# A change to a kernel

A Trainium2 kernel in Tile for eight cores. Each change is traced through the code before it is run; then its result is given, and at the end why.

## The inputs

From the reference program:

~~~python
D_MODEL = 1024
BATCH = 1
SEQ = 1024
DEPTH = 1
CHUNK = 64
HEAD_DIM = 64
RWKV_WIDTH = D_MODEL // 2
ATT_WIDTH = D_MODEL - RWKV_WIDTH
MIX_WIDTH = RWKV_WIDTH + ATT_WIDTH
RWKV_HEADS = RWKV_WIDTH // HEAD_DIM
ATT_HEADS = ATT_WIDTH // HEAD_DIM
KV_HEADS = 2
GROUP = ATT_HEADS // KV_HEADS
KV_WIDTH = KV_HEADS * HEAD_DIM
WINDOW = 128
WINDOW_CHUNKS = WINDOW // CHUNK
DECAY_LORA = 32
ICLR_LORA = 32
VALUE_LORA = 32
GATE_LORA = 96
D_FF = 2816
CONV_WIDTH = 3
N_ATT_COLS = ATT_WIDTH + 2 * KV_WIDTH
N_RWKV_COLS0 = 3 * RWKV_WIDTH + DECAY_LORA + ICLR_LORA + GATE_LORA
N_RWKV_COLS = N_RWKV_COLS0 + VALUE_LORA
N_IN0 = N_ATT_COLS + N_RWKV_COLS0
N_IN = N_ATT_COLS + N_RWKV_COLS
RMS_EPS = 1e-6
LNX_EPS = 64e-5
NEG_INF = -1e30
kernel_name = "hybrid_rwkv7_swa_sink_convffn_adaln"
~~~

The reference program's inputs, by name, type and shape, before any split over the cores:

~~~text
x: bfloat16 [1, 1024, 1024]
c: bfloat16 [1, 1024]
ada_w: bfloat16 [1, 1024, 6144]
ada_b: bfloat16 [1, 6144]
norm_mix_g: bfloat16 [1, 1024]
norm_ffn_g: bfloat16 [1, 1024]
w_in0: bfloat16 [1024, 2464]
w_in: bfloat16 [0, 1024, 2496]
shift_mu0: bfloat16 [1696]
shift_mu: bfloat16 [0, 1728]
rwkv_w0: bfloat16 [1, 512]
rwkv_w_up: bfloat16 [1, 32, 512]
rwkv_a0: bfloat16 [1, 512]
rwkv_a_up: bfloat16 [1, 32, 512]
rwkv_v0: bfloat16 [0, 512]
rwkv_v_up: bfloat16 [0, 32, 512]
rwkv_g_up: bfloat16 [1, 96, 512]
rwkv_k_k: bfloat16 [1, 512]
rwkv_k_a: bfloat16 [1, 512]
rwkv_r_k: bfloat16 [1, 8, 64]
rwkv_lnx_g: bfloat16 [1, 512]
rwkv_lnx_b: bfloat16 [1, 512]
attn_q_gain: bfloat16 [1, 64]
attn_k_gain: bfloat16 [1, 64]
attn_sinks: bfloat16 [1, 8]
w_out: bfloat16 [1, 1024, 1024]
ffn_w_up: bfloat16 [1, 1024, 5632]
ffn_conv_w: bfloat16 [1, 3, 5632]
ffn_conv_b: bfloat16 [1, 5632]
ffn_w_down: bfloat16 [1, 2816, 1024]
~~~

## The kernel

This version passes the check below. Parts that the changes do not touch are left out, as marked.

~~~python
import math
import ml_dtypes
import numpy as np
import concourse.bass as bass
import concourse.tile as tile
from concourse import mybir
from concourse.libnrt import logical_to_physical_core_id
from concourse.replica_groups import PhysicalAddress, get_dma_mask_from_physical
BF = mybir.dt.bfloat16
F32 = mybir.dt.float32
U8 = mybir.dt.uint8
ACT = mybir.ActivationFunctionType
OP = mybir.AluOpType
GROUPS = [list(range(8))]
E05 = math.exp(-0.5)
REF = 32.0 * E05
NEG = -1e30
def input_shard_spec():
    s = ("core_a", "core_b", "hbm")
    return {
        "x": (None, s, None),
        "ada_w": (None, None, s),
# ... lines 23 to 54 left out
def kernel(tc, ins, outs):
    nc = tc.nc
    V, A, G, T, SP = nc.vector, nc.scalar, nc.gpsimd, nc.tensor, nc.sync
# ... lines 58 to 66 left out
    with es:
        keep = es.enter_context(tc.sbuf_pool(name="keep", bufs=1))
        wp = es.enter_context(tc.sbuf_pool(name="wp", bufs=1))
        ps = es.enter_context(tc.psum_pool(name="ps", bufs=4))
        def after(a, b, kind=mybir.DependencyClass.Sync):
            tc.add_manual_dep(a.ins, b.ins.name, mybir.DependencyInfo(kind, mybir.DependencyReason.DATA), reason="order")
        NOSYNC = mybir.DependencyClass.NoSync
        def bank(dt=F32):
            return ps.tile([128, 512 if dt == F32 else 1024], dt, name="b", tag="b")
        def abank(dt=F32):
            return ps.tile([128, 512 if dt == F32 else 1024], dt, name="a", tag="a", bufs=2)
        def cbank(dt=F32):
            return ps.tile([128, 512 if dt == F32 else 1024], dt, name="c", tag="c", bufs=1)
        def gbank(dt=F32):
            return ps.tile([128, 512 if dt == F32 else 1024], dt, name="g", tag="g", bufs=1)
        p1 = tc.sbuf_pool(name="p1", bufs=1)
        p1p = p1.__enter__()
        pe = tc.sbuf_pool(name="pe", bufs=1, side="right")
        pep = pe.__enter__()
        adaw = pep.tile([128, 8, 768], BF, name="adaw")
        wr = pep.tile([128, 8, 3, 64], BF, name="wr")
        xall = pep.tile([128, 4, 8, 256], BF, name="xall")
        xs = pep.tile([128, 1024], BF, name="xs")
        xsT = pep.tile([128, 8, 128], BF, name="xsT")
        junk = pep.tile([128, 1024], BF, name="junk")
        wl = pep.tile([128, 8, 160], BF, name="wl")
        hown = pep.tile([128, 8, 192], BF, name="hown")
        wa = pep.tile([128, 8, 768], BF, name="wa")
        hT = pep.tile([128, 8, 1088], BF, name="hT")
        xo = p1p.tile([128, 1024], BF, name="xo")
        SP.dma_start(out=xo[:], in_=x[0])
        A.preload_act_table_set("natural_log_exp_and_others")
        crow = p1p.tile([16, 128], BF, name="crow")
        A.dma_start(out=crow[0:8, :], in_=ins["c"][0, :].rearrange("(k p) -> k p", p=128))
        A.dma_start(out=crow[8:16, :], in_=ins["norm_mix_g"][0, :].rearrange("(k p) -> k p", p=128))
        adav = ins["ada_w"][0].rearrange("(k p) n -> p k n", p=128)
        cons = keep.tile([128, 576], BF, name="cons")
        A.dma_start(out=cons[:], in_=cst_d[:])
        adab = p1p.tile([6, 128], BF, name="adab")
        A.dma_start(out=adab[:], in_=ins["ada_b"][0, :].rearrange("(j p) -> j p", p=128))
# ... lines 107 to 110 left out
        def load_wr(m):
            return SP.dma_start(out=wr[:, :, m, :], in_=wv[:, :, bass.ds(pid * 64 + (768 + 512 * m), 64)])
        load_wr(1)
        NR = 8
        prow = p1p.tile([NR, 128], BF, name="prow")
        V.memset(prow[:], 0.0)
        def dup(eng, row, ap, prow=prow):
            return eng.dma_start(out=prow[row:row + 1, :].rearrange("o (t c) -> o t c", t=2),
                          in_=ap.unsqueeze(0).unsqueeze(0).to_broadcast([1, 2, 64]))
        mu = ins["shift_mu0"]
        R_W0, R_A0, R_KK, R_MR, R_MK, R_MV, R_ML, R_MG = range(8)
        R_KA, R_RK, R_LG, R_LB, R_QG, R_KG = range(6)
        prow2 = p1p.tile([6, 128], BF, name="prow2")
        G.dma_start(out=prow[R_MR:R_MR + 3, :].rearrange("m (t c) -> m t c", t=2),
                    in_=mu[0:1536].rearrange("(m c) -> m c", m=3)[:, bass.ds(pid * 64, 64)].unsqueeze(1).to_broadcast([3, 2, 64]))
        dup(G, R_ML, mu[1536:1600])
        G.dma_start(out=prow[R_MG:R_MG + 1, 0:96], in_=mu[1600:1696].unsqueeze(0))
        for r, src in ((R_KA, ins["rwkv_k_a"][0, :]), (R_RK, ins["rwkv_r_k"][0, 0, :]), (R_LG, ins["rwkv_lnx_g"][0, :]),
                       (R_LB, ins["rwkv_lnx_b"][0, :]), (R_QG, ins["attn_q_gain"][0, :]), (R_KG, ins["attn_k_gain"][0, :])):
            dup(SP, r, src, prow2)
        lup = p1p.tile([128, 2, 64], BF, name="lup")
        V.memset(lup[0:64], 0.0)
        G.dma_start(out=lup[0:32, 0, :], in_=ins["rwkv_w_up"][0])
        G.dma_start(out=lup[32:64, 1, :], in_=ins["rwkv_a_up"][0])
        dup(G, R_W0, ins["rwkv_w0"][0, :])
        dup(G, R_A0, ins["rwkv_a0"][0, :])
        dup(G, R_KK, ins["rwkv_k_k"][0, :])
        ident = cons[:, 0:128]
        oblk = cons[:, 128:256]
        cmat = cons[:, 256:384]
        ones = cons[:, 384:512]
        i64 = cons[:, 512:576]
        ident32 = keep.tile([128, 128], F32, name="ident32")
        V.tensor_copy(out=ident32[:], in_=ident)
        refp = keep.tile([128, 5], F32, name="refp")
        for i, val in enumerate((REF, -REF, 64e-5, 1e-6, 1.0)):
            G.memset(refp[:, i:i + 1], val)
        wb = cbank()
        def warm(n, behind=None):
            for i in range(n):
                t = T.matmul(wb[:], ident, cons[:, 0:512], start=True, stop=True)
                if behind is not None and i == 0:
                    after(t, behind, NOSYNC)
            return t
        pb = abank(BF)
        T.transpose(pb[:, 0:16], crow[:], ident[0:16, 0:16])
        cT = keep.tile([128, 16], F32, name="cT")
        V.tensor_copy(out=cT[:], in_=pb[:, 0:16])
        cth = p1p.tile([128, 8], F32, name="cth")
        A.activation(out=cth[:], in_=cT[:, 0:8], func=ACT.Exp, scale=-1.0)
        V.tensor_scalar(out=cth[:], in0=cth[:], scalar1=1.0, scalar2=None, op0=OP.add)
        V.reciprocal(out=cth[:], in_=cth[:])
        csil = p1p.tile([128, 8], BF, name="csil")
        V.tensor_tensor(out=csil[:], in0=cth[:], in1=cT[:, 0:8], op=OP.mult)
        ss = p1p.tile([128, 1], F32, name="ss")
        A.activation(out=junk[:], in_=xo[:], func=ACT.Square, accum_out=ss[:])
        A.activation(out=ss[:], in_=ss[:], func=ACT.Ln, scale=1.0 / 1024, bias=refp[:, 3:4])
        rst_i = A.activation(out=ss[:], in_=ss[:], func=ACT.Exp, scale=-0.5)
        V.tensor_scalar(out=xs[:], in0=xo[:], scalar1=ss[:, 0:1], scalar2=None, op0=OP.mult)
        pt = bank(BF)
        for k in range(8):
            T.transpose(pt[:, 128 * k:128 * k + 128], xs[:, 128 * k:128 * k + 128], ident)
        V.tensor_copy(out=xsT[:], in_=pt[:].rearrange("p (k t) -> p k t", k=8))
        xoT = keep.tile([128, 8, 130], F32, name="xoT")
        pt = bank(BF)
        for k in range(8):
            xol = T.transpose(pt[:, 128 * k:128 * k + 128], xo[:, 128 * k:128 * k + 128], ident)
        A.copy(out=xoT[:, :, 2:130], in_=pt[:].rearrange("p (k t) -> p k t", k=8))
        pa = abank()
        for j in range(6):
            for k in range(8):
                t_ = T.matmul(pa[:, j:j + 1], adaw[:, k, 128 * j:128 * j + 128], csil[:, k:k + 1],
                              start=(k == 0), stop=(k == 7))
                after(t_, xol, NOSYNC)
        m6 = p1p.tile([128, 6], F32, name="m6")
        V.tensor_copy(out=m6[:], in_=pa[:, 0:6])
        pa2 = abank()
        w1_ = warm(7, T.transpose(pa2[0:6, 0:128], m6[:], ident32[:]))
        m6r = keep.tile([6, 128], F32, name="m6r")
        m6i = V.tensor_tensor(out=m6r[:], in0=pa2[0:6, 0:128], in1=adab[:], op=OP.add)
        pp = abank(BF)
        after(T.transpose(pp[:, 0:NR], prow[:], ident[0:NR, 0:NR]), w1_, NOSYNC)
        prm = keep.tile([128, 32], F32, name="prm")
        V.tensor_copy(out=prm[:, 0:NR], in_=pp[:, 0:NR])
        def P(i):
            return prm[:, i:i + 1]
        V.tensor_scalar(out=prm[:, 16:21], in0=prm[:, R_MR:R_MG + 1], scalar1=-1.0, scalar2=1.0, op0=OP.mult, op1=OP.add)
        M1 = {R_MR: 16, R_MK: 17, R_MV: 18, R_ML: 19, R_MG: 20}
        V.tensor_scalar(out=prm[:, 21:23], in0=prm[:, R_W0:R_A0 + 1], scalar1=0.5, scalar2=None, op0=OP.mult)
        HW0, HA0 = P(21), P(22)
        mall = keep.tile([48, 128], F32, name="mall")
        with tc.collective(replica_groups=GROUPS, shared_outs=[mall[:], xall[:]], sems=5) as cc:
            def gather(q):
                return cc.remote_dma_broadcast_einops(xall[:, q], xsT[:, 2 * q:2 * q + 2, :].rearrange("p k t -> p (k t)"),
                                                      remote_sem=cc.sems[q], repeat="R p f -> S p R f")
# ... lines 206 to 215 left out
        mod = keep.tile([128, 48], F32, name="mod")
        modi = V.tensor_copy(out=mod[:], in_=pm[:, 0:48])
        SH1, SC1, G1, SH2, SC2, G2 = [mod[:, 8 * s:8 * s + 8] for s in range(6)]
        gs1 = keep.tile([128, 8], F32, name="gs1")
        V.scalar_tensor_tensor(out=gs1[:], in0=SC1, scalar=1.0, in1=cT[:, 8:16], op0=OP.add, op1=OP.mult)
        G.memset(hT[:, :, 0:64], 0.0)
        htm = []
        for k in range(8):
            o = hT[:, k, 64:1088].rearrange("p (r t) -> p r t", r=8)
            i = xall[:, k // 2, :, 128 * (k % 2):128 * (k % 2) + 128]
            if k in (3, 5):
                A.activation(out=o, in_=i, func=ACT.Identity, scale=gs1[:, k:k + 1], bias=SH1[:, k:k + 1])
            else:
                htm.append(V.tensor_scalar(out=o, in0=i, scalar1=gs1[:, k:k + 1], scalar2=SH1[:, k:k + 1],
                                           op0=OP.mult, op1=OP.add))
        late = [load_wr(0), load_wr(2)]
        msk = p1p.tile([128, 1024], U8, name="msk")
        late.append(SP.dma_start(out=msk[:], in_=msk_d[:]))
        late.append(SP.dma_start(out=wa[:], in_=wv[:, :, 0:768]))
        late.append(SP.dma_start(out=wl[:, :, 64:160], in_=wv[:, :, 2368:2464]))
        gup = p1p.tile([96, 64], BF, name="gup")
        late.append(SP.dma_start(out=gup[:], in_=ins["rwkv_g_up"][0]))
        amk = p1p.tile([128, 192], BF, name="amk")
        late.append(SP.dma_start(out=amk[:], in_=am_d[bass.ds(pid, 1), :, :].rearrange("o p c -> p (o c)")))
        snk = p1p.tile([128, 8], BF, name="snk")
        late.append(SP.dma_start(out=snk[:], in_=ins["attn_sinks"][0, :].partition_broadcast(128)))
        wout = wp.tile([128, 8, 1024], BF, name="wout")
        late.append(SP.dma_start(out=wout[:], in_=ins["w_out"][0].rearrange("(k p) n -> p k n", p=128)))
        flg = keep.tile([128, 1], F32, name="flg")
        late.append(SP.dma_start(out=flg[:], in_=fl_d[bass.ds(pid, 1), :, :].rearrange("o p c -> p (o c)")))
        cw = ins["ffn_conv_w"]
        frow = keep.tile([128, 2, 128], BF, name="frow")
        V.memset(frow[:], 0.0)
        late.append(SP.dma_start(out=frow[0:44, 0, :], in_=ins["ffn_conv_b"][0, :].rearrange("(f p) -> f p", p=128)))
        late.append(SP.dma_start(out=frow[64:108, 0, :], in_=cw[0, 0, :].rearrange("(f p) -> f p", p=128)))
        late.append(SP.dma_start(out=frow[0:44, 1, :], in_=cw[0, 1, :].rearrange("(f p) -> f p", p=128)))
        late.append(SP.dma_start(out=frow[64:108, 1, :], in_=cw[0, 2, :].rearrange("(f p) -> f p", p=128)))
        g2row = keep.tile([8, 128], BF, name="g2row")
        late.append(SP.dma_start(out=g2row[:], in_=ins["norm_ffn_g"][0, :].rearrange("(k p) -> k p", p=128)))
        for d in late:
            after(d, modi)
        tanh_set = A.preload_act_table_set("exp_and_others")
        after(tanh_set, rst_i, NOSYNC)
        after(V.tensor_copy(out=lup[64:128], in_=lup[0:64]), htm[0], NOSYNC)
        def proj(w_of_k, b, ks, behind=None):
            for k in ks:
                for h in range(2):
                    pl_ = T.matmul(b[64 * h:64 * h + 64, :], w_of_k(k), hT[:, k, 64 + 512 * h:576 + 512 * h],
                                   start=(k == 0), stop=(k == 7))
                    if behind:
                        after(pl_, behind, NOSYNC)
            return pl_
        blkr = (bank(), bank(), bank())
        wlkr = (wl[:, :, 0:64], wr[:, :, 1, :], wr[:, :, 0, :])
        for n, ks in ((0, (0, 1)), (1, (0, 1)), (0, (2, 3)), (1, (2, 3)), (0, (4, 5)), (0, (6, 7)), (1, (4, 5, 6, 7)), (2, range(5))):
            prl = proj(lambda k: wlkr[n][:, k, :], blkr[n], ks)
        vbank = cbank()
        last = [None]
        def shift(b, mi, dt=BF):
            st = p1p.tile([128, 514], BF, name=f"st{mi}", tag="st", bufs=2)
            sti = A.activation(out=st[:, 1:513], in_=b[:], func=ACT.Copy, scale=P(mi))
            if mi == R_MV:
                after(sti, pti, NOSYNC)
            V.memset(st[0:64, 0:1], 0.0)
            V.tensor_copy(out=st[64:128, 0:1], in_=st[0:64, 512:513])
            p = p1p.tile([128, 512], dt, name=f"p{mi}")
            if mi == R_MV:
                return b, st, p
            last[0] = V.scalar_tensor_tensor(out=p[:], in0=b[:], scalar=P(M1[mi]), in1=st[:, 0:512], op0=OP.mult, op1=OP.add)
            return p
        pl = shift(blkr[0], R_ML)
        th = p1p.tile([128, 512], BF, name="th")
# ... lines 288 to 290 left out
        def lora(wi, src):
            b = abank()
            for h in (0, 64):
                lol = T.matmul(b[h:h + 64, :], lup[h:h + 64, wi, :], src[h:h + 64, :], start=True, stop=True)
                after(lol, prl, NOSYNC)
            return b, lol
        pw, _ = lora(0, th)
        pal, lol = lora(1, pl)
        prl = proj(lambda k: wr[:, k, 0, :], blkr[2], (5, 6, 7), lol)
        kkr = p1p.tile([128, 512], BF, name="kkr")
        V.tensor_scalar(out=kkr[:], in0=pk[:], scalar1=P(R_KK), scalar2=None, op0=OP.mult)
        ksq = p1p.tile([128, 512], BF, name="ksq")
        G.tensor_tensor(out=ksq[:], in0=kkr[:], in1=kkr[:], op=OP.mult)
        pn = bank()
        pnl = T.matmul(pn[:], oblk, ksq[:], start=True, stop=True)
        after(pnl, prl, NOSYNC)
        pr = shift(blkr[2], R_MR)
        pp2 = abank(BF)
        after(T.transpose(pp2[:, 0:6], prow2[:], ident[0:6, 0:6]), prl, NOSYNC)
        prm2 = keep.tile([128, 16], F32, name="prm2")
        after(V.tensor_copy(out=prm2[:, 0:6], in_=pp2[:, 0:6]), pki, NOSYNC)
        def P2(i):
            return prm2[:, i:i + 1]
        V.tensor_scalar(out=prm2[:, 8:9], in0=P2(R_KA), scalar1=0.5, scalar2=None, op0=OP.mult)
        V.tensor_scalar(out=prm2[:, 9:10], in0=P2(R_KA), scalar1=-0.5, scalar2=1.0, op0=OP.mult, op1=OP.add)
        V.scalar_tensor_tensor(out=prm2[:, 10:11], in0=P2(R_QG), scalar=0.125, in1=P2(R_KG), op0=OP.mult, op1=OP.mult)
        HKA, FKA = P2(8), P2(9)
        pvl_ = proj(lambda k: wr[:, k, 2, :], vbank, range(8), pnl)
        tw = p1p.tile([128, 512], F32, name="tw", tag="f0", bufs=1)
        twi = A.activation(out=tw[:], in_=pw[:], func=ACT.Tanh, scale=0.5, bias=HW0)
        V.tensor_scalar(out=tw[:], in0=tw[:], scalar1=-0.5 * E05, scalar2=-0.5 * E05, op0=OP.mult, op1=OP.add)
        ta = p1p.tile([128, 512], BF, name="ta")
        tai = A.activation(out=ta[:], in_=pal[:], func=ACT.Tanh, scale=0.5, bias=HA0)
        rset = p1p.tile([128, 512], BF, name="rset")
        V.memset(rset[:], 1.0)
        V.memset(rset[:].rearrange("p (c t) -> p c t", c=8)[:, :, 0:1], 0.0)
        cum = p1p.tile([128, 512], F32, name="cum", tag="f1", bufs=1)
        V.tensor_tensor_scan(out=cum[:], data0=rset[:], data1=tw[:], initial=0.0, op0=OP.mult, op1=OP.add)
        Pt = p1p.tile([128, 8, 68], BF, name="Pt")
        G.memset(Pt[:, :, 3:4], math.exp(REF))
        cum8 = cum[:].rearrange("p (c t) -> p c t", c=8)
        Pc = p1p.tile([128, 8], F32, name="Pc")
        iP = p1p.tile([128, 512], BF, name="iP")
        log_set = A.preload_act_table_set("natural_log_exp_and_others")
        rn = p1p.tile([128, 512], F32, name="rn", tag="f2", bufs=1)
        lni = A.activation(out=rn[:], in_=pn[:], func=ACT.Ln)
        A.activation(out=iP[:], in_=cum[:], func=ACT.Exp, scale=-1.0, bias=refp[:, 1:2])
        A.activation(out=rn[:], in_=rn[:], func=ACT.Exp, scale=-1.0)
        A.activation(out=Pt[:, :, 4:68], in_=cum8, func=ACT.Exp, bias=refp[:, 0:1])
        pti = A.activation(out=Pc[:], in_=cum8[:, :, 63], func=ACT.Exp)
        for t in (thi, twi, tai):
            after(log_set, t, NOSYNC)
        after(lni, log_set, NOSYNC)
        pvb, pvs, pv = shift(vbank, R_MV)
        AR = p1p.tile([128, 2, 512], BF, name="AR")
        s8 = lambda t: t[:].rearrange("p (c t) -> p c t", c=8)
        nega = p1p.tile([128, 512], BF, name="nega")
        V.tensor_scalar(out=nega[:], in0=ta[:], scalar1=-0.5, scalar2=-0.5, op0=OP.mult, op1=OP.add)
        bt = p1p.tile([128, 512], BF, name="bt")
        V.tensor_tensor(out=nega[:], in0=nega[:], in1=kkr[:], op=OP.mult)
        V.tensor_tensor(out=nega[:], in0=nega[:], in1=iP[:], op=OP.mult)
        V.tensor_tensor(out=AR[:, 0, :].rearrange("p (c t) -> p c t", c=8), in0=s8(kkr), in1=Pt[:, :, 3:67], op=OP.mult)
        V.scalar_tensor_tensor(out=bt[:], in0=rn[:], scalar=1e24, in1=nega[:], op0=OP.min, op1=OP.mult)
        V.tensor_tensor(out=AR[:, 1, :].rearrange("p (c t) -> p c t", c=8), in0=s8(pr), in1=Pt[:, :, 4:68], op=OP.mult)
        k2 = p1p.tile([128, 512], BF, name="k2")
        ta2 = p1p.tile([128, 512], BF, name="ta2")
        G.tensor_scalar(out=ta2[:], in0=ta[:], scalar1=HKA, scalar2=FKA, op0=OP.mult, op1=OP.add)
        G.tensor_tensor(out=k2[:], in0=pk[:], in1=ta2[:], op=OP.mult)
        kt = p1p.tile([128, 512], BF, name="kt")
        kti = G.tensor_tensor(out=kt[:], in0=k2[:], in1=iP[:], op=OP.mult)
        rk = p1p.tile([128, 512], BF, name="rk")
        after(G.tensor_tensor(out=rk[:], in0=pr[:], in1=k2[:], op=OP.mult), kti, NOSYNC)
        G.tensor_scalar(out=rk[:], in0=rk[:], scalar1=P2(R_RK), scalar2=None, op0=OP.mult)
        V.tensor_copy(out=hown[:], in_=hT[:, :, bass.ds(pid * 128, 192)])
        bq = abank()
        for a in range(4):
            for k in range(8):
                ql_ = T.matmul(bq[:, 128 * a:128 * a + 128], wa[:, k, 128 * a:128 * a + 128],
                               hown[:, k, 64:192], start=(k == 0), stop=(k == 7))
                after(ql_, pvl_, NOSYNC)
        Q = [slice(0, 64), slice(64, 128)]
        GB = p1p.tile([128, 8, 2, 64], BF, name="GB")
        GK = p1p.tile([128, 8, 2, 64], BF, name="GK")
        M0 = p1p.tile([128, 8, 64], BF, name="M0")
        for t in (GB, GK, M0):
            V.memset(t[:], 0.0)
        mk1 = msk[:, 0:512].rearrange("p (c t) -> p c t", c=4)
        mk2 = msk[:, 512:1024].rearrange("p (c t) -> p c t", c=8)
# ... lines 379 to 382 left out
        mk14 = msk[:, 0:512].rearrange("p (c a t) -> p c a t", c=4, a=2)
        bm = [bank(), bank()]
        bs = [bank(), bank()]
        for h in range(2):
            for _, cl, e in hsubs(h):
                T.matmul(bm[h][Q[e], 64 * cl:64 * cl + 64], AR[Q[h], 0, tsl(cl, e)], bt[Q[h], tsl(cl, e)], start=True, stop=True)
            for _, cl, e in hsubs(h):
                matl = T.matmul(bs[h][Q[e], 128 * cl:128 * cl + 128], bt[Q[h], tsl(cl, e)], AR[Q[h], :, tsl(cl, e)],
                         start=True, stop=True)
            V.copy_predicated(out=M0[:, 4 * h:4 * h + 4, :], mask=mk2[:, 0:4, :],
                              data=bm[h][:, 0:256].rearrange("p (c t) -> p c t", c=4))
            gbi = V.copy_predicated(out=GB[:, 4 * h:4 * h + 4, 0, :], mask=mk14[:, :, 0, :],
                              data=bs[h][:].rearrange("p (c a t) -> p c a t", c=4, a=2)[:, :, 0, :])
        bkv = abank()
        for k in range(8):
            kvl_ = T.matmul(bkv[:, 0:192], wa[:, k, 512:640], hown[:, k, :], start=(k == 0), stop=(k == 7))
            after(kvl_, matl, NOSYNC)
        MR = p1p.tile([128, 8, 3, 64], BF, name="MR", tag="MR", bufs=2)
        pin = lambda a, b: (after(a, b, NOSYNC), a)[1]
        inv0 = V.tensor_tensor(out=MR[:, :, 2, :], in0=GB[:, :, 0, :], in1=i64.unsqueeze(1).to_broadcast([128, 8, 64]), op=OP.add)
        sql = []
        def square(h, m, mt, dst, both=True):
            b = bank()
            for _, cl, e in hsubs(h):
                c = 4 * h + cl
                q_ = T.matmul(b[Q[e], 128 * cl:128 * cl + 64], mt(Q[e], c), m(Q[e], c), start=True, stop=True)
                if both:
                    T.matmul(b[Q[e], 128 * cl + 64:128 * cl + 128], m(Q[e], c), mt(Q[e], c), start=True, stop=True)
            ev = A.copy if h == 0 else V.tensor_copy
            n_ = 2 if both else 1
            sql.append(q_)
            return ev(out=dst[:, 4 * h:4 * h + 4, 0:n_, :], in_=b[:].rearrange("p (c a t) -> p c a t", c=4, a=2)[:, :, 0:n_, :])
        mev = [square(h, lambda q, c: M0[q, c, :], lambda q, c: GB[q, c, 0, :], MR) for h in range(2)]
        pin(inv0, mev[1])
        after(V.scalar_tensor_tensor(out=pv[:], in0=pvb[:], scalar=P(M1[R_MV]), in1=pvs[:, 0:512], op0=OP.mult, op1=OP.add), gbi, NOSYNC)
        def incl(vb):
            for h in range(2):
                pin(V.copy_predicated(out=GB[:, 4 * h:4 * h + 4, 1, :], mask=mk14[:, :, 1, :],
                                  data=bs[h][:].rearrange("p (c a t) -> p c a t", c=4, a=2)[:, :, 1, :]), vb)
        TM = p1p.tile([128, 8, 3, 64], BF, name="TM")
        X = p1p.tile([128, 8, 128], BF, name="X")
        def time_major(h, pb_, ab):
            b = cbank(BF)
            for cl in range(4):
                t1 = slice(128 * cl, 128 * cl + 128)
                for n, src in enumerate((AR[Q[h], 0, t1], bt[Q[h], t1], kt[Q[h], t1], pv[Q[h], t1])):
                    o = 256 * cl + 64 * n
                    pin(T.transpose(b[:, o:o + 64], src, ident[Q[h], Q[h]]), pb_)
            src = b[:].rearrange("p (c n t) -> p c n t", c=4, n=4)
            pin(A.copy(out=X[:, 4 * h:4 * h + 4, 0:64], in_=src[:, :, 0, :]), ab)
            pin(A.copy(out=TM[:, 4 * h:4 * h + 4, :, :], in_=src[:, :, 1:4, :]), ab)
        qT = p1p.tile([128, 4, 128], BF, name="qT")
        A.copy(out=qT[:], in_=bq[:].rearrange("p (a t) -> p a t", a=4))
        asq = p1p.tile([128, 704], BF, name="asq")
        A.activation(out=asq[:, 0:512], in_=bq[:], func=ACT.Square)
        A.activation(out=asq[:, 512:704], in_=bkv[:, 0:192], func=ACT.Square)
        bgo = gbank()
        for k in range(8):
            bgl_ = T.matmul(bgo[0:96, 0:129], wl[:, k, 64:160], hown[:, k, 63:192], start=(k == 0), stop=(k == 7))
            after(bgl_, sql[1], NOSYNC)
        gst = p1p.tile([96, 128], BF, name="gst")
        A.activation(out=gst[:], in_=bgo[0:96, 0:128], func=ACT.Copy, scale=prm[0:96, R_MG:R_MG + 1])
        gl = p1p.tile([96, 128], F32, name="gl")
        V.scalar_tensor_tensor(out=gl[:], in0=bgo[0:96, 1:129], scalar=prm[0:96, 20:21], in1=gst[:], op0=OP.mult, op1=OP.add)
        after(A.activation(out=gl[:], in_=gl[:], func=ACT.Exp, scale=-1.0), lni, NOSYNC)
        A.activation(out=gl[:], in_=gl[:], func=ACT.Ln, bias=refp[0:96, 4:5])
        gso = p1p.tile([96, 128], BF, name="gso")
        A.activation(out=gso[:], in_=gl[:], func=ACT.Exp, scale=-1.0)
        gall = p1p.tile([96, 8, 128], BF, name="gall")
        with tc.collective(replica_groups=GROUPS, shared_outs=[gall[:]], sems=1) as cc:
            n_ = cc.remote_dma_broadcast_einops(gall[:], gso[:], remote_sem=cc.sems[0], repeat="R p f -> S p R f")
            cc.wait_inc(cc.sems[0], n_, acquire=[gall[:]])
        va = p1p.tile([96, 128], BF, name="va")
        vb = p1p.tile([96, 128], BF, name="vb")
        an = p1p.tile([128, 200], F32, name="an")
        def values(pb_, ab):
            for j, t_ in enumerate((va, vb)):
                for k in range(8):
                    pin(T.matmul(bkv[0:96, 192 + 128 * j:320 + 128 * j], hown[:, k, 96 * j:96 * j + 96], wa[:, k, 640:768],
                                 start=(k == 0), stop=(k == 7)), pb_)
            pin(A.copy(out=va[:], in_=bkv[0:96, 192:320]), ab)
            pin(A.copy(out=vb[:], in_=bkv[0:96, 320:448]), ab)
        def norms(pb_, ab):
            ban = abank()
            for a in range(4):
                pin(T.matmul(ban[:, 2 * a:2 * a + 2], asq[:, 128 * a:128 * a + 128], oblk[:, ::64], start=True, stop=True), pb_)
            pin(T.matmul(ban[:, 8:200], oblk, asq[:, 512:704], start=True, stop=True), pb_)
            pin(A.activation(out=an[:], in_=ban[:, 0:200], func=ACT.Ln, scale=1.0 / 64, bias=refp[:, 3:4]), ab)
            A.activation(out=an[:], in_=an[:], func=ACT.Exp, scale=-0.5)
        def akv(pb_, ab):
            b = cbank()
            for h, cl, e in subs:
                c = 4 * h + cl
                pin(T.matmul(b[Q[e], 64 * c:64 * c + 64], GK[Q[e], c, 0, :], TM[Q[e], c, 2, :], start=True, stop=True), pb_)
            pin(A.copy(out=X[:, :, 64:128], in_=b[:].rearrange("p (c t) -> p c t", c=8)), ab)
        def mat1(dst, src, h, pb_, vb):
            b = cbank()
            for _, cl, e in hsubs(h):
                pin(T.matmul(b[Q[e], 128 * cl:128 * cl + 128], src[Q[h], tsl(cl, e)], AR[Q[h], :, tsl(cl, e)],
                             start=True, stop=True), pb_)
            pin(V.copy_predicated(out=dst[:, 4 * h:4 * h + 4, :, :].rearrange("p c a t -> p c (a t)"), mask=mk1,
                                  data=b[:].rearrange("p (c t) -> p c t", c=4)), vb)
        nsnk = p1p.tile([128, 8], F32, name="nsnk")
        pin(V.tensor_scalar(out=nsnk[:], in0=snk[:], scalar1=-1.0, scalar2=None, op0=OP.mult), inv0)
        mx = p1p.tile([128, 8], F32, name="mx")
        nmx = p1p.tile([128, 8], F32, name="nmx")
        den = p1p.tile([128, 8], F32, name="den")
        es_ = p1p.tile([128, 8], F32, name="es_")
        prb = p1p.tile([128, 8, 192], BF, name="prb")
        def score_mm(a, b_, pb_, get=None):
            s = slice(64 * b_, 64 * b_ + 64)
            b = (get or abank)()
            pin(T.matmul(b[:, 0:384].rearrange("p (i t) -> p i t", i=2), ident, amk[:].unsqueeze(1).to_broadcast([128, 2, 192]),
                         start=True, stop=False), pb_)
            for i in range(2):
                sl_ = T.matmul(b[:, 192 * i:192 * i + 192], qT[s, 2 * a + i, :], kT[s, a, :], start=False, stop=(i == 1))
            return b, sl_
        def scores(a, b_, b, vb):
            hs = slice(4 * a + b_, 4 * a + 4, 2)
            pin(V.tensor_reduce(out=mx[:, hs], in_=b[:, 0:384].rearrange("p (i t) -> p i t", i=2), axis=mybir.AxisListType.X, op=OP.max), vb)
            V.scalar_tensor_tensor(out=nmx[:, hs], in0=mx[:, hs], scalar=-1.0, in1=an[:, hs], op0=OP.mult, op1=OP.mult)
            V.tensor_tensor(out=nmx[:, hs], in0=nmx[:, hs], in1=nsnk[:, hs], op=OP.min)
            for i in range(2):
                g = 4 * a + 2 * i + b_
                A.activation(out=prb[:, g, :], in_=b[:, 192 * i:192 * i + 192], func=ACT.Exp, bias=nmx[:, g:g + 1],
                             scale=an[:, g:g + 1], accum_out=den[:, g:g + 1])
        def normalise(a, vb):
            h4 = slice(4 * a, 4 * a + 4)
            pin(V.tensor_tensor(out=es_[:, h4], in0=nmx[:, h4], in1=nsnk[:, h4], op=OP.subtract), vb)
            A.activation(out=es_[:, h4], in_=es_[:, h4], func=ACT.Exp)
            pin(V.tensor_tensor(out=den[:, h4], in0=den[:, h4], in1=es_[:, h4], op=OP.add), vb)
            V.reciprocal(out=den[:, h4], in_=den[:, h4])
            for g in range(4 * a, 4 * a + 4):
                n_ = V.tensor_scalar(out=prb[:, g, :], in0=prb[:, g, :], scalar1=den[:, g:g + 1], scalar2=None, op0=OP.mult)
            return n_
        kT = p1p.tile([128, 2, 192], BF, name="kT")
        def keys(b_, vb):
                pin(V.scalar_tensor_tensor(out=kT[Q[b_], b_, :], in0=bkv[Q[b_], 0:192], scalar=prm2[Q[b_], 10:11], in1=an[Q[b_], 8:200],
                                           op0=OP.mult, op1=OP.mult), vb)
                pin(V.tensor_copy(out=kT[Q[1 - b_], b_, :], in_=kT[Q[b_], b_, :]), vb)
        sb = []
        for n in range(1, 6):
            Mn = p1p.tile([128, 8, 3, 64], BF, name="MR", tag="MR", bufs=2)
            if n < 5:
                nev = [square(h, lambda q, c: MR[q, c, 0, :], lambda q, c: MR[q, c, 1, :], Mn, n < 4) for h in range(2)]
            bt_ = [gbank(), bank()]
            tev = []
            for h in range(2):
# ... lines 531 to 539 left out
                else:
                    tev.append(V.tensor_tensor(out=Mn[:, 4:8, 2, :], in0=src, in1=MR[:, 4:8, 2, :], op=OP.add))
            if n == 1:
                incl(mev[1])
# ... lines 544 to 558 left out
        Xc = p1p.tile([128, 8, 128], BF, name="Xc")
        for h in range(2):
            b = bank()
            for _, cl, e in hsubs(h):
                c = 4 * h + cl
# ... lines 564 to 569 left out
        GT = p1p.tile([128, 8, 64], BF, name="GT")
        HZ = p1p.tile([128, 8, 2, 64], F32, name="HZ")
        V.memset(HZ[:, :, 0, :], 0.0)
        bs = [bank(), bank()]
        bh = [bank(), bank()]
        v4 = lambda b, lo: b[:, lo:lo + 256].rearrange("p (c t) -> p c t", c=4)
        for e in range(2):
            for h in range(2):
                T.matmul(bs[e][Q[h], 0:256].rearrange("p (c t) -> p c t", c=4), i64[Q[e], :],
                         i64[Q[e], :].unsqueeze(1).to_broadcast([64, 4, 64]), start=True, stop=False)
                for cl in range(4):
                    T.matmul(bs[e][Q[h], 64 * cl:64 * cl + 64], Xc[Q[e], 4 * h + cl, 0:64], TM[Q[e], 4 * h + cl, 0, :],
                             start=False, stop=(cl == 3))
            A.copy(out=GT[:, e::2, :], in_=v4(bs[e], 0))
        for e in range(2):
# ... lines 585 to 589 left out
            V.tensor_tensor(out=HZ[:, e::2, 1, :], in0=v4(bh[e], 0),
                            in1=Pc[:, e::2].unsqueeze(2).to_broadcast([128, 4, 64]), op=OP.mult)
        Z = p1p.tile([128, 8, 2, 64], BF, name="Z")
        for i in (0, 4):
            V.tensor_copy(out=Z[:, i, 0, :], in_=i64)
            V.memset(Z[:, i, 1, :], 0.0)
        ZE = p1p.tile([128, 2, 2, 64], BF, name="ZE")
        ET = p1p.tile([128, 64], BF, name="ET")
        SS = p1p.tile([128, 2, 64], BF, name="SS")
        QT = p1p.tile([128, 8, 64], BF, name="QT")
        y1 = p1p.tile([128, 512], F32, name="y1", tag="f0", bufs=1)
        W = p1p.tile([128, 512], BF, name="W")
        def step(i):
            b = bank()
            p = slice(0, 64) if i == 7 else slice(0, 128)
            for h in range(1 if i == 7 else 2):
                m_ = T.matmul(b[Q[h], 0:128], GT[Q[h], i, :], Z[Q[h], i, :, :], start=True, stop=True)
            v_ = V.scalar_tensor_tensor(out=ZE[p, i // 4, :, :] if i % 4 == 3 else Z[p, i + 1, :, :],
                                   in0=b[p, 0:128].rearrange("p (a t) -> p a t", a=2),
                                   scalar=Pc[p, i:i + 1], in1=HZ[p, i, :, :], op0=OP.mult, op1=OP.add)
            return m_, v_
        def qt(e):
            b = (cbank, bank)[e]()
            for h in range(2):
                for cl in range(4):
                    T.matmul(b[Q[h], 64 * cl:64 * cl + 64], Xc[Q[e], 4 * h + cl, 0:64], GB[Q[e], 4 * h + cl, 1, :],
                             start=True, stop=True)
            V.tensor_tensor(out=QT[:, e::2, :], in0=v4(b, 0),
                            in1=AR[:, 1, :].rearrange("p (c t) -> p c t", c=8)[:, e::2, :], op=OP.add)
            for h in range(2):
                for cl in range(4):
# ... lines 621 to 624 left out
        for j in range(4):
            step(j)
            m_, v_ = step(4 + j)
            if j == 0:
                bb = cbank()
                pin(T.matmul(bb[:], oblk, rk[:], start=True, stop=True), m_)
                bon = p1p.tile([128, 512], BF, name="bon")
                pin(A.copy(out=bon[:], in_=bb[:]), v_)
                G.tensor_tensor(out=bon[:], in0=bon[:], in1=pv[:], op=OP.mult)
                G.tensor_scalar(out=bon[:], in0=bon[:], scalar1=P2(R_LB), scalar2=None, op0=OP.add)
            if j == 1:
                sb.append(score_mm(1, 0, m_, gbank)[0])
# ... lines 637 to 645 left out
        for h, i in [(h, i) for i in range(8) for h in range(2) if 8 * h + i > 3]:
            bwl = T.matmul(bw[Q[h], 64 * i:64 * i + 64], Z[Q[h], i, 0, :], QT[Q[h], i, :], start=True, stop=True)
        b = bank(BF)
        T.transpose(b[Q[1], 0:64], ZE[Q[1], 0, 0, :], ident[Q[1], Q[1]])
        T.transpose(b[Q[0], 0:64], ZE[Q[0], 1, 0, :], ident[Q[0], Q[0]])
        V.tensor_copy(out=ET[:], in_=b[:, 0:64])
        b = bank()
        T.matmul(b[Q[0], 0:64], ET[Q[0], :], ZE[Q[0], 0, 1, :], start=True, stop=True)
        V.tensor_tensor(out=SS[Q[1], 0, :], in0=b[Q[0], 0:64], in1=ZE[Q[0], 1, 1, :], op=OP.add)
        A.copy(out=W[:, 256:512], in_=bw[:, 256:512])
        wl_ = A.copy(out=W[Q[1], 0:256], in_=bw[Q[1], 0:256])
        T.matmul(b[Q[1], 0:64], ET[Q[1], :], SS[Q[1], 0, :], start=True, stop=True)
        ssl = V.tensor_tensor(out=SS[Q[1], 1, :], in0=b[Q[1], 0:64], in1=ZE[Q[1], 0, 1, :], op=OP.add)
        scores(1, 1, sb[3], v_)
        prl_ = normalise(1, ssl)
        by = bank()
        yb = p1p.tile([128, 512], BF, name="yb")
        ysq = p1p.tile([128, 512], BF, name="ysq")
        rv = p1p.tile([128, 512], F32, name="rv", tag="f1", bufs=1)
        rvb = p1p.tile([128, 512], BF, name="rvb")
        HC = (slice(0, 256), slice(256, 512))
# ... lines 667 to 678 left out
        sg = p1p.tile([128, 512], BF, name="sg")
        pin(A.copy(out=sg[:], in_=bg[:]), wl_)
        G.tensor_tensor(out=bon[:], in0=bon[:], in1=sg[:], op=OP.mult)
        bcs, bvs = [bank(), bank()], [gbank(), bank()]
        for c in range(2):
            ybl = V.tensor_tensor(out=yb[:, HC[c]], in0=by[:, HC[c]], in1=y1[:, HC[c]], op=OP.add)
# ... lines 685 to 693 left out
        pab = p1p.tile([96, 2, 2, 4, 128], BF, name="pab")
# ... lines 695 to 710 left out
        oH = keep.tile([128, 12, 2], BF, name="oH")
        V.tensor_copy(out=oH[:, 0:4, :], in_=bo[:].rearrange("p (a t) -> p a t", a=4)[:, :, 126:128])
        oT = keep.tile([128, 4, 130], BF, name="oT")
        A.copy(out=oT[:, :, 2:130], in_=bo[:].rearrange("p (a t) -> p a t", a=4))
        z = p1p.tile([128, 512], BF, name="z")
        ysend = keep.tile([64, 8, 130], BF, name="ysend")
# ... lines 717 to 725 left out
        V.tensor_copy(out=ysend[:, 1:8, 0:2], in_=ysend[:, 0:7, 128:130])
        pe.__exit__(None, None, None)
        w1 = es.enter_context(tc.sbuf_pool(name="w1", bufs=1, side="right", reuse_waits="tile"))
        NFT = 22
        NU1, ND1 = 8, 4
# ... lines 731 to 733 left out
        def load_up(pool, behind=None):
            q = len(wup)
            t = pool.tile([128, 8, 2, 256], BF, name=f"wup{q}")
            for g in range(2):
                d = SP.dma_start(out=t[:, :, g, :], in_=wuv[:, :, g, 256 * q:256 * q + 256])
                if behind:
                    after(d, behind)
            wup.append(t)
        def load_dn(pool, behind=None):
            q = len(wdn)
            t = pool.tile([128, 2, 1024], BF, name=f"wdn{q}")
            d = SP.dma_start(out=t[:], in_=wdv[:, 2 * q:2 * q + 2, :])
            if behind:
                after(d, behind)
            wdn.append(t)
        for q in range(NU1 - 1):
            load_up(w1)
        G.tensor_copy(out=oH[:, 4:12, :], in_=xoT[:, :, 128:130])
        oall = keep.tile([128, 8, 24], BF, name="oall")
# ... lines 753 to 758 left out
        G.tensor_copy(out=oT[:, :, 0:2], in_=prev_[:, 0:4, :])
        G.tensor_copy(out=xoT[:, :, 0:2], in_=prev_[:, 4:12, :])
# ... lines 761 to 764 left out
        fpm = keep.tile([128, 264], F32, name="fpm")
        pin(V.tensor_copy(out=fpm[:], in_=pt[:, 0:264]), ysl)
        CB = lambda f: fpm[:, f:f + 1]
        CW = lambda j, f: fpm[:, (64, 128, 192)[j] + f:(64, 128, 192)[j] + f + 1]
        gs2 = keep.tile([128, 8], F32, name="gs2")
        V.scalar_tensor_tensor(out=gs2[:], in0=SC2, scalar=1.0, in1=fpm[:, 256:264], op0=OP.add, op1=OP.mult)
        yall = keep.tile([64, 8, 130], BF, name="yall")
# ... lines 772 to 783 left out
        yT = keep.tile([128, 4, 130], BF, name="yT")
        yv = yall[:].rearrange("p (a b) f -> p b a f", b=2)
        yti = V.tensor_copy(out=yT[0:64], in_=yv[:, 0])
        V.tensor_copy(out=yT[64:128], in_=yv[:, 1])
        p1.__exit__(None, None, None)
        w2 = es.enter_context(tc.sbuf_pool(name="w2", bufs=1, reuse_waits="tile"))
        for what in "dddduddudduddud":
            if what == "u":
                load_up(w1 if len(wup) < NU1 else w2, yti)
            else:
                load_dn(w1 if len(wdn) < ND1 else w2, yti)
        p2 = es.enter_context(tc.sbuf_pool(name="p2", bufs=1, reuse_waits="tile"))
        xm = p2.tile([128, 8, 130], F32, name="xm")
        bms = abank()
        xqs = []
        for m in range(8):
# ... lines 800 to 806 left out
            xq = p2.tile([128, 130], BF, name=f"xq{m}")
# ... lines 808 to 813 left out
        rs = p2.tile([128, 130], F32, name="rs")
        A.activation(out=rs[:], in_=bms[:, 0:130], func=ACT.Ln, scale=1.0 / 1024, bias=refp[:, 3:4])
        rse = A.activation(out=rs[:], in_=rs[:], func=ACT.Exp, scale=-0.5)
        after(A.preload_act_table_set("silu_and_others"), rse, NOSYNC)
        h2 = p2.tile([128, 8, 130], BF, name="h2")
        sh2f = keep.tile([128, 8], F32, name="sh2f")
        after(V.tensor_scalar(out=sh2f[:], in0=SH2, scalar1=flg[:, 0:1], scalar2=None, op0=OP.mult), yti, NOSYNC)
        xn2 = p2.tile([128, 8, 130], F32, name="xn2")
# ... lines 822 to 829 left out
        gT = p2.tile([128, NFT, 128], BF, name="gT")
        ring = [0]
        def ubank():
            ring[0] += 1
            return (bank, abank, bank, bank, abank, bank, gbank)[ring[0] % 7]()
        def up_mm(b, f, g, k):
            T.matmul(b[:, 0:130], wup[f // 2][:, k, g, 128 * (f % 2):128 * (f % 2) + 128], h2[:, k, :], start=(k == 0), stop=(k == 7))
        def up_act(bs, f):
            acc = []
            for g in range(2):
                b = bs[g]
                fi = 22 * g + f
                t = p2.tile([128, 128], F32, name=f"t{g}", tag=f"t{g}", bufs=3)
# ... lines 843 to 846 left out
            sl = p2.tile([128, 128], F32, name="sl", tag="sl", bufs=3)
            A.activation(out=sl[:], in_=acc[0][:], func=ACT.Silu)
            (V if f >= NFT - 2 else G).tensor_tensor(out=gT[:, f, :], in0=sl[:], in1=acc[1][:], op=OP.mult)
        def down_mm(o, m, f, t=slice(0, 128), first=True, last=True):
            return T.matmul(o, wdn[f // 2][:, f % 2, 128 * m:128 * m + 128], gT[:, f, t], start=(f == 0 and first), stop=(f == NFT - 1 and last))
        FIRST, LAG = 2, 5
# ... lines 853 to 876 left out
        xf = p2.tile([128, 8, 128], BF, name="xf")
        pieces = []
        PIECES = ((0, 2, 0, 128), (2, 4, 0, 128), (4, 6, 0, 128), (6, 8, 0, 64), (6, 8, 64, 128))
        for lo_, hi, r0, r1 in PIECES:
# ... lines 881 to 895 left out
            piece = p2.tile([r1 - r0, n_], BF, name=f"piece{lo_}_{r0}")
            A.copy(out=piece[:], in_=pt[0:r1 - r0, 0:n_])
            pieces.append(piece)
        whole = {lo_: p2.tile([128, 8, 128 * (hi - lo_)], BF, name=f"got{lo_}") for lo_, hi, r0, r1 in PIECES if r0 == 0}
        got = [whole[lo_][r0:r1] for lo_, hi, r0, r1 in PIECES]
# ... lines 901 to 913 left out
~~~

## The check

Each version is built for the chip and then run in the instruction-level simulator with its race detector on. The run must end, and the outputs must be finite and agree with the reference within bounds. A version can fail by a data race, a semaphore race, a deadlock, NaN or inf, wrong values, a read of memory that it has not written, or a refusal by the build. The simulator fills memory that was never written with NaN and refuses most reads of bytes that still belong to an earlier tile. Tile gives a tile its slot at its first write; tiles of one tag take their slots in the order in which the code first writes them, while other ready work may be reordered; a deadlock over slots is found when the kernel is built.

## Change 1, to the kernel above

~~~diff
--- before.py
+++ after.py
@@ -257,6 +257,9 @@
         tanh_set = A.preload_act_table_set("exp_and_others")
         after(tanh_set, rst_i, NOSYNC)
         after(V.tensor_copy(out=lup[64:128], in_=lup[0:64]), htm[0], NOSYNC)
+        rset = p1p.tile([128, 512], BF, name="rset")
+        G.memset(rset[:], 1.0)
+        G.memset(rset[:].rearrange("p (c t) -> p c t", c=8)[:, :, 0:1], 0.0)
         def proj(w_of_k, b, ks, behind=None):
             for k in ks:
                 for h in range(2):
@@ -302,8 +305,9 @@
         ksq = p1p.tile([128, 512], BF, name="ksq")
         G.tensor_tensor(out=ksq[:], in0=kkr[:], in1=kkr[:], op=OP.mult)
         pn = bank()
-        pnl = T.matmul(pn[:], oblk, ksq[:], start=True, stop=True)
-        after(pnl, prl, NOSYNC)
+        for i in range(4):
+            pnl = T.matmul(pn[:, 2 * i:2 * i + 2], ksq[:, 128 * i:128 * i + 128], oblk[:, ::64], start=True, stop=True)
+            after(pnl, prl, NOSYNC)
         pr = shift(blkr[2], R_MR)
         pp2 = abank(BF)
         after(T.transpose(pp2[:, 0:6], prow2[:], ident[0:6, 0:6]), prl, NOSYNC)
@@ -321,36 +325,37 @@
         V.tensor_scalar(out=tw[:], in0=tw[:], scalar1=-0.5 * E05, scalar2=-0.5 * E05, op0=OP.mult, op1=OP.add)
         ta = p1p.tile([128, 512], BF, name="ta")
         tai = A.activation(out=ta[:], in_=pal[:], func=ACT.Tanh, scale=0.5, bias=HA0)
-        rset = p1p.tile([128, 512], BF, name="rset")
-        V.memset(rset[:], 1.0)
-        V.memset(rset[:].rearrange("p (c t) -> p c t", c=8)[:, :, 0:1], 0.0)
+        nega = p1p.tile([128, 512], BF, name="nega")
+        A.activation(out=nega[:], in_=ta[:], func=ACT.Copy, scale=-0.5, bias=-0.5)
+        G.tensor_tensor(out=nega[:], in0=nega[:], in1=kkr[:], op=OP.mult)
         cum = p1p.tile([128, 512], F32, name="cum", tag="f1", bufs=1)
-        V.tensor_tensor_scan(out=cum[:], data0=rset[:], data1=tw[:], initial=0.0, op0=OP.mult, op1=OP.add)
+        cumi = V.tensor_tensor_scan(out=cum[:], data0=rset[:], data1=tw[:], initial=0.0, op0=OP.mult, op1=OP.add)
+        rn = p1p.tile([128, 8], F32, name="rn")
+        rnb = p1p.tile([128, 8], BF, name="rnb")
+        after(V.reciprocal(out=rn[:], in_=pn[:, 0:8]), cumi, NOSYNC)
+        V.tensor_scalar(out=rnb[:], in0=rn[:], scalar1=1e24, scalar2=None, op0=OP.min)
+        rnp = bank()
+        for i in range(4):
+            T.matmul(rnp[:, 128 * i:128 * i + 128], rnb[:, 2 * i:2 * i + 2].unsqueeze(2).to_broadcast([128, 2, 64]), ident, start=True, stop=True)
         Pt = p1p.tile([128, 8, 68], BF, name="Pt")
         G.memset(Pt[:, :, 3:4], math.exp(REF))
         cum8 = cum[:].rearrange("p (c t) -> p c t", c=8)
         Pc = p1p.tile([128, 8], F32, name="Pc")
         iP = p1p.tile([128, 512], BF, name="iP")
-        log_set = A.preload_act_table_set("natural_log_exp_and_others")
-        rn = p1p.tile([128, 512], F32, name="rn", tag="f2", bufs=1)
-        lni = A.activation(out=rn[:], in_=pn[:], func=ACT.Ln)
-        A.activation(out=iP[:], in_=cum[:], func=ACT.Exp, scale=-1.0, bias=refp[:, 1:2])
-        A.activation(out=rn[:], in_=rn[:], func=ACT.Exp, scale=-1.0)
+        iPi = A.activation(out=iP[:], in_=cum[:], func=ACT.Exp, scale=-1.0, bias=refp[:, 1:2])
         A.activation(out=Pt[:, :, 4:68], in_=cum8, func=ACT.Exp, bias=refp[:, 0:1])
         pti = A.activation(out=Pc[:], in_=cum8[:, :, 63], func=ACT.Exp)
         for t in (thi, twi, tai):
-            after(log_set, t, NOSYNC)
-        after(lni, log_set, NOSYNC)
+            after(iPi, t, NOSYNC)
+        log_set = A.preload_act_table_set("natural_log_exp_and_others")
+        after(log_set, pti, NOSYNC)
         pvb, pvs, pv = shift(vbank, R_MV)
         AR = p1p.tile([128, 2, 512], BF, name="AR")
         s8 = lambda t: t[:].rearrange("p (c t) -> p c t", c=8)
-        nega = p1p.tile([128, 512], BF, name="nega")
-        V.tensor_scalar(out=nega[:], in0=ta[:], scalar1=-0.5, scalar2=-0.5, op0=OP.mult, op1=OP.add)
         bt = p1p.tile([128, 512], BF, name="bt")
-        V.tensor_tensor(out=nega[:], in0=nega[:], in1=kkr[:], op=OP.mult)
         V.tensor_tensor(out=nega[:], in0=nega[:], in1=iP[:], op=OP.mult)
         V.tensor_tensor(out=AR[:, 0, :].rearrange("p (c t) -> p c t", c=8), in0=s8(kkr), in1=Pt[:, :, 3:67], op=OP.mult)
-        V.scalar_tensor_tensor(out=bt[:], in0=rn[:], scalar=1e24, in1=nega[:], op0=OP.min, op1=OP.mult)
+        V.tensor_tensor(out=bt[:], in0=rnp[:], in1=nega[:], op=OP.mult)
         V.tensor_tensor(out=AR[:, 1, :].rearrange("p (c t) -> p c t", c=8), in0=s8(pr), in1=Pt[:, :, 4:68], op=OP.mult)
         k2 = p1p.tile([128, 512], BF, name="k2")
         ta2 = p1p.tile([128, 512], BF, name="ta2")
@@ -363,7 +368,7 @@
         G.tensor_scalar(out=rk[:], in0=rk[:], scalar1=P2(R_RK), scalar2=None, op0=OP.mult)
         V.tensor_copy(out=hown[:], in_=hT[:, :, bass.ds(pid * 128, 192)])
         bq = abank()
-        for a in range(4):
+        for a in range(2):
             for k in range(8):
                 ql_ = T.matmul(bq[:, 128 * a:128 * a + 128], wa[:, k, 128 * a:128 * a + 128],
                                hown[:, k, 64:192], start=(k == 0), stop=(k == 7))
@@ -393,10 +398,12 @@
                               data=bm[h][:, 0:256].rearrange("p (c t) -> p c t", c=4))
             gbi = V.copy_predicated(out=GB[:, 4 * h:4 * h + 4, 0, :], mask=mk14[:, :, 0, :],
                               data=bs[h][:].rearrange("p (c a t) -> p c a t", c=4, a=2)[:, :, 0, :])
+        for a in range(2, 4):
+            for k in range(8):
+                ql_ = T.matmul(bq[:, 128 * a:128 * a + 128], wa[:, k, 128 * a:128 * a + 128],
+                               hown[:, k, 64:192], start=(k == 0), stop=(k == 7))
+                after(ql_, matl, NOSYNC)
         bkv = abank()
-        for k in range(8):
-            kvl_ = T.matmul(bkv[:, 0:192], wa[:, k, 512:640], hown[:, k, :], start=(k == 0), stop=(k == 7))
-            after(kvl_, matl, NOSYNC)
         MR = p1p.tile([128, 8, 3, 64], BF, name="MR", tag="MR", bufs=2)
         pin = lambda a, b: (after(a, b, NOSYNC), a)[1]
         inv0 = V.tensor_tensor(out=MR[:, :, 2, :], in0=GB[:, :, 0, :], in1=i64.unsqueeze(1).to_broadcast([128, 8, 64]), op=OP.add)
@@ -436,15 +443,18 @@
         asq = p1p.tile([128, 704], BF, name="asq")
         A.activation(out=asq[:, 0:512], in_=bq[:], func=ACT.Square)
         A.activation(out=asq[:, 512:704], in_=bkv[:, 0:192], func=ACT.Square)
+        for k in range(8):
+            kvl_ = T.matmul(bkv[:, 0:192], wa[:, k, 512:640], hown[:, k, :], start=(k == 0), stop=(k == 7))
+            after(kvl_, sql[1], NOSYNC)
         bgo = gbank()
         for k in range(8):
             bgl_ = T.matmul(bgo[0:96, 0:129], wl[:, k, 64:160], hown[:, k, 63:192], start=(k == 0), stop=(k == 7))
-            after(bgl_, sql[1], NOSYNC)
+            after(bgl_, kvl_, NOSYNC)
         gst = p1p.tile([96, 128], BF, name="gst")
         A.activation(out=gst[:], in_=bgo[0:96, 0:128], func=ACT.Copy, scale=prm[0:96, R_MG:R_MG + 1])
         gl = p1p.tile([96, 128], F32, name="gl")
         V.scalar_tensor_tensor(out=gl[:], in0=bgo[0:96, 1:129], scalar=prm[0:96, 20:21], in1=gst[:], op0=OP.mult, op1=OP.add)
-        after(A.activation(out=gl[:], in_=gl[:], func=ACT.Exp, scale=-1.0), lni, NOSYNC)
+        after(A.activation(out=gl[:], in_=gl[:], func=ACT.Exp, scale=-1.0), log_set, NOSYNC)
         A.activation(out=gl[:], in_=gl[:], func=ACT.Ln, bias=refp[0:96, 4:5])
         gso = p1p.tile([96, 128], BF, name="gso")
         A.activation(out=gso[:], in_=gl[:], func=ACT.Exp, scale=-1.0)
~~~

### Trace

1. The hunks, in the diff's order.
   a. `rset` moves up, and its two memsets go from `V` to `G`.
   b. `pn` (tag "b") changes from one `[128,512]` product to four `[128,2]` products in columns 0:8.
   c. `nega` is made by `A` (Copy) and `G`. `cumi` is named. `rn` becomes `[128,8]` from `V.reciprocal`, `rnb` is new in BF, and `rnp` is a new bank of tag "b". The Exp calls run before `log_set`, `lni` goes, and `bt` reads `rnp`.
   d. The `bq` matmuls (tag "a") are cut to `a` 0..1.
   e. `a` 2..3 of `bq` come after `matl`. The eight matmuls into `bkv[:, 0:192]` are removed there, while `bkv = abank()` stays.
   f. The eight `bkv` matmuls reappear after the `asq` lines, behind `sql[1]`. `bgo` follows `kvl_`, and the `gl` Exp follows `log_set`.

2. `rset`. Both memsets are on `G`, into SBUF in BF, and the second overwrites column 0 of each group of 64. The first reader is `V.tensor_tensor_scan`, traced later, so Tile orders it after both writes. The size is unchanged. Nothing here fails.

3. `pn`: do the indices still match? `T.matmul(pn[:, 2 * i:2 * i + 2], ksq[:, 128 * i:128 * i + 128], oblk[:, ::64], ...)` has K=128, M=128 tokens, N=2. `oblk[:, ::64]` is columns 0 and 64, one per half. For i=0 columns 0:2 hold tokens 0..127; for i=1, columns 2:4; for i=3, columns 6:8 hold tokens 384..511. Each product is a closed group with `start=True, stop=True`. The Trainium skill (PSUM page) says that such a start clears bits and not data over the bank, so the columns already finished survive. `V.reciprocal(out=rn[:], in_=pn[:, 0:8])` reads exactly the written columns.

4. `rnp`: does the expansion restore the layout? The stationary operand is `rnb[:, 2i:2i+2]` broadcast to `[128,2,64]`, so M=128, with `ident` moving. The output at partition m, column n is `rnb[n, 2i + m//64]`: the half m//64 and token 128i+n. That equals the old `rn` at the same place. The old value was exp(-ln(pn)) = 1/pn, and the new one is 1/pn with the 1e24 cap before the product. Rounding to BF adds a relative error of about 2^-9, in a value that ends in BF `bt` anyway. Both operands are BF, and i=3 writes columns 384:512, so all 512 columns that `bt` reads are filled.
   `V.tensor_tensor(out=bt[:], in0=rnp[:], in1=nega[:])` takes one PSUM input, which is legal for VectorE.

5. Slots of tag "b" (4). `blkr` takes three and `pn` the fourth, so `rnp` waits for `blkr[0]`, whose last reader is the shift that makes `pl`. `pl` is needed by `lora(1, pl)`, which is ahead of `pn` in the chain, so this slot comes free. Then `bm[0]`, `bs[0]`, `bm[1]` and `bs[1]` follow `blkr[1]`, `blkr[2]`, `pn` and `rnp`. `rnp` ends at `bt`, and the first `bm` matmul needs `bt` anyway. No cycle is closed by the printed lines.

6. `nega` and the table order. `A.activation(out=nega[:], in_=ta[:], func=ACT.Copy, scale=-0.5, bias=-0.5)` gives -0.5·ta-0.5, as before. `G` multiplies it by `kkr`, both in SBUF, then `V` multiplies by `iP`. The writes are chained on one tile, so Tile orders them. The Exps that make `iP`, `Pt` and `Pc` now run with `exp_and_others`, which holds exp and tanh by the Trainium skill (ScalarE page). `log_set` follows `pti`, and the later `gl` Exp is held behind `log_set`. `lni` has no printed use left.

7. `bq` in two parts. `a`=0 and 1 fill columns 0:256, `a`=2 and 3 fill 256:512 after `matl`. Each 128-column group opens with k=0 and closes with k=7 before the next opens, so a later start cannot cut an open sum. The readers `A.copy(out=qT[:], in_=bq[:]...)` and the Square of `bq[:]` are traced after both loops. This place holds.

8. `bkv`. Who writes `bkv[:, 0:192]` before its first read? In the new order the lines are:
   `bkv = abank()` (no write),
   `A.activation(out=asq[:, 512:704], in_=bkv[:, 0:192], func=ACT.Square)`,
   then `for k in range(8): kvl_ = T.matmul(bkv[:, 0:192], ...)`.
   The context lines of the hunk show the Square directly above the added loop. The earlier loop, the only write to `bkv` ahead of the Square in the printed code, was removed.

9. Could an omitted line write it first? Lines 379 to 382 lie before `bkv = abank()` exists. Between `bkv = abank()` and the Square the printed code runs without a gap: `MR`, `inv0`, `square`, `incl`, `time_major`, `qT`, `asq`. None writes `bkv`. `values` and `keys` are defined later and touch `bkv` later.

10. Can Tile turn the order round? Its dependencies follow the traced order of accesses. A read traced before a write makes the write wait for the read (write after read), never the reverse. `after(kvl_, sql[1], NOSYNC)` orders only the matmuls behind `square`, and says nothing to the Square. So no schedule has the Square see the k=7 result.

11. What does the read meet? Tile gives a slot at the first write, and at this read `bkv` has had none. Tag "a" has two slots, used earlier by `pw`, `pal`, `pp2` and `bq` among others. The bytes are therefore not `bkv`'s: either no slot is assigned yet, or the bank holds an earlier tile's data. The simulator refuses such a read. If it somehow went through, `asq[:, 512:704]` would carry stale squares into `norms`, and from there the key norms in `an[:, 8:200]`; that would be a later wrong value.

12. Remaining places. `bgo` follows `kvl_` on TensorE, with `kvl_` defined just above. `keys` and `values` read and write `bkv` after its matmuls, so only the Square is misplaced. Space shrinks: `rn` goes from 2048 to 32 bytes a partition, and `rnb` adds 16.

13. Weighing. The layout change through `pn`, `rnb` and `rnp` comes out right, and the slot chain of tag "b" closes. The Square of `bkv[:, 0:192]` is traced ahead of every write of that tile, on every schedule. The forecast is a read of memory not written by its tile. It may show while the build places the tile, which leaves some weight for a refusal by the build.

Verdict before the run: it reads memory that it has not written, or goes out of bounds (chance of passing: 3 in 100).

### Result

The version was refused by the build.

~~~text
AssertionError: matmul: the stationary operand (lhsT) lowers to [[8, 128], [1, 2], [0, 64]], which must be a [K, M] pattern with exactly one free dimension (got 3 dims including the partition dim); slice or rearrange lhsT so its free dims merge (the compiler back end: "RHS AP can only have one free dimension")
~~~

## Trying a fix

The build refuses the stationary operand as [[8, 128], [1, 2], [0, 64]]. The 8 is the row of `rnb`, 128 its partitions, [1, 2] the two columns `2 * i:2 * i + 2`, and [0, 64] the repeat from `unsqueeze(2).to_broadcast([128, 2, 64])`. Steps 1 and 0 cannot merge, so the new `rnp` matmul has two free dimensions where one is allowed. The repair must supply 128 adjacent columns: the capping `tensor_scalar` can write each reciprocal 64 times into a `[128, 512]` `rnb`. Exchanging the operands would lose the transposition to token columns. This stop hides the fault of steps 8 to 11: the Square of `bkv[:, 0:192]` is traced before its first write. It must follow the eight `kvl_` matmuls, which keeps them at their new place.

~~~diff
--- before.py
+++ after.py
@@ -332,10 +332,11 @@
         cumi = V.tensor_tensor_scan(out=cum[:], data0=rset[:], data1=tw[:], initial=0.0, op0=OP.mult, op1=OP.add)
         rn = p1p.tile([128, 8], F32, name="rn")
-        rnb = p1p.tile([128, 8], BF, name="rnb")
+        rnb = p1p.tile([128, 512], BF, name="rnb")
         after(V.reciprocal(out=rn[:], in_=pn[:, 0:8]), cumi, NOSYNC)
-        V.tensor_scalar(out=rnb[:], in0=rn[:], scalar1=1e24, scalar2=None, op0=OP.min)
+        V.tensor_scalar(out=rnb[:].rearrange("p (c t) -> p c t", c=8), in0=rn[:].unsqueeze(2).to_broadcast([128, 8, 64]),
+                        scalar1=1e24, scalar2=None, op0=OP.min)
         rnp = bank()
         for i in range(4):
-            T.matmul(rnp[:, 128 * i:128 * i + 128], rnb[:, 2 * i:2 * i + 2].unsqueeze(2).to_broadcast([128, 2, 64]), ident, start=True, stop=True)
+            T.matmul(rnp[:, 128 * i:128 * i + 128], rnb[:, 128 * i:128 * i + 128], ident, start=True, stop=True)
         Pt = p1p.tile([128, 8, 68], BF, name="Pt")
         G.memset(Pt[:, :, 3:4], math.exp(REF))
@@ -443,8 +444,8 @@
         asq = p1p.tile([128, 704], BF, name="asq")
         A.activation(out=asq[:, 0:512], in_=bq[:], func=ACT.Square)
-        A.activation(out=asq[:, 512:704], in_=bkv[:, 0:192], func=ACT.Square)
         for k in range(8):
             kvl_ = T.matmul(bkv[:, 0:192], wa[:, k, 512:640], hown[:, k, :], start=(k == 0), stop=(k == 7))
             after(kvl_, sql[1], NOSYNC)
+        A.activation(out=asq[:, 512:704], in_=bkv[:, 0:192], func=ACT.Square)
         bgo = gbank()
         for k in range(8):
~~~

Each slice of `rnb` now has one free dimension of 128 adjacent elements, and column 64(2i+h)+j holds the reciprocal of half h, so `rnp` keeps its values. The Square follows every write of `bkv[:, 0:192]`. `rnb` grows from 16 to 1024 bytes a partition, about half of the old `rn`, though tag "f2" may have another user. A left-out use of `lni`, the bias on `ACT.Copy`, or a slot cycle could still fail; a pass is more likely. Chance of passing: 78 in 100.

The patched version passed the check.

The run confirms that the patch cures the refused operand; the patched version was not run on a chip. The moved Square was not tested alone, so that hunk is not proven. "must supply 128 adjacent columns" is too strong: the message asks for "exactly one free dimension". The patch keeps the whole change; `rnb` takes 1008 bytes a partition more, and the capping `tensor_scalar` writes 512 elements a partition in place of 8.

## Why change 1 failed

The rule stands in the message: the stationary operand is a [K, M] pattern with exactly one free dimension; here the free dimensions [1, 2] and [0, 64] do not merge: 0 × 64 = 0, not 1. Before the change there was no `rnp` matmul: VectorE read the full-width `rn`, and `pn` had the plain `oblk` as its stationary operand.

On a chip. The build refuses this version, so no program exists and nothing reaches a chip.

The trace in hindsight. Step 4 went wrong. It quoted the stationary operand as "broadcast to `[128,2,64]`, so M=128", worked out the values correctly, and let the matmul pass after looking only at its values, dtype and columns; the one thing it called legal was the single PSUM input of `bt`. It assumed that a two-level free pattern flattens to 128 columns. The kernel puts a multi-dimensional broadcast in the moving operand, as in `i64[Q[e], :].unsqueeze(1).to_broadcast([64, 4, 64])`, and that does not make one legal as lhsT.

Steps 8 to 11 found a separate fault, the misplaced Square, by the code's order, and the patched version moves the Square below the matmuls; no run shows how it would have failed by itself. Step 13 ranked it first, although the `rnp` matmul is built earlier in the code, and its words that the change through `pn`, `rnb` and `rnp` comes out right repeat the omission of step 4.

Step 5 holds on tag "b": with the `xs` and `xo` transposes taking two earlier turns, the bank that `rnp` waits for is the one four turns back, `blkr[0]`, and its only printed readers are the two inside the `shift` that makes `pl`.

To carry over. When a change makes a broadcast or stepped view the stationary operand of a matmul, write out its [step, count] pairs and check that the free dimensions merge into one; the right element values do not make the pattern legal.
